# A change to a kernel

A Trainium2 kernel in Tile. Each change is traced through the code before it is run; then its result is given, and at the end why.

## The inputs

From the reference program:

~~~python
D_MODEL = 2048
BATCH = 1
SEQ = 256
DEPTH = 1
DEC_BATCH = 8
DEC_SEQ = 8
PAST_LEN = 2048
PAGE_SIZE = 128
MIX_WIDTH = D_MODEL
M_WIDTH = MIX_WIDTH // 2
M_HEADS = 4
M_DH = M_WIDTH // M_HEADS
G_WIDTH = MIX_WIDTH // 2
G_HEADS = 4
G_DK = G_WIDTH // 2 // G_HEADS
G_DV = G_WIDTH // G_HEADS
G_LOWRANK = 16
GLA_NORMALIZER = 16.0
D_FF = 11 * D_MODEL // 4
CONV_W = 3
CHUNK = 128
EPS = 1e-6
NEG_BIG = -1e30
kernel_name = "hybrid_mlstm_gla_convffn_step"
_drawn_inputs = setup_inputs
def setup_inputs(seed: int = 0) -> dict:
    key = jax.random.key(seed)
    ks = jax.random.split(key, 32)
    n_in = sum(_in_sizes())
    nrm = jax.random.normal
    f32 = jnp.float32
    return {
        "x_prompt": nrm(ks[0], (BATCH, SEQ, D_MODEL), f32),
        "x_sample": nrm(ks[1], (DEC_BATCH, DEC_SEQ, D_MODEL), f32),
        "state_mlstm_C": 0.05 * nrm(ks[2], (DEPTH, DEC_BATCH, M_HEADS, M_DH, M_DH), f32),
        "state_mlstm_n": 0.05 * nrm(ks[3], (DEPTH, DEC_BATCH, M_HEADS, M_DH), f32),
        "state_mlstm_m": nrm(ks[4], (DEPTH, DEC_BATCH, M_HEADS), f32),
        "state_gla_S": 0.05 * nrm(ks[5], (DEPTH, DEC_BATCH, G_HEADS, G_DK, G_DV), f32),
        "state_ffn_conv": nrm(ks[6], (DEPTH, DEC_BATCH, CONV_W - 1, D_FF), f32),
        "w_in": nrm(ks[7], (DEPTH, D_MODEL, n_in), f32) * D_MODEL ** -0.5,
        "mlstm_i_bias": 0.1 * nrm(ks[8], (DEPTH, M_HEADS), f32),
        "mlstm_f_bias": 3.0 + 0.5 * nrm(ks[9], (DEPTH, M_HEADS), f32),
        "gla_alpha_up": nrm(ks[10], (DEPTH, G_LOWRANK, G_HEADS * G_DK), f32) * G_LOWRANK ** -0.5,
        "gla_alpha_bias": 0.01 * nrm(ks[11], (DEPTH, G_HEADS * G_DK), f32),
        "mlstm_head_norm_w": 1.0 + 0.05 * nrm(ks[12], (DEPTH, M_WIDTH), f32),
        "gla_head_norm_w": 1.0 + 0.05 * nrm(ks[13], (DEPTH, G_WIDTH), f32),
        "w_branch_a": nrm(ks[14], (DEPTH, M_WIDTH, D_MODEL), f32) * M_WIDTH ** -0.5,
        "w_branch_b": nrm(ks[15], (DEPTH, G_WIDTH, D_MODEL), f32) * G_WIDTH ** -0.5,
        "w_out": nrm(ks[16], (DEPTH, D_MODEL, D_MODEL), f32) * D_MODEL ** -0.5,
        "norm_mix_w": 1.0 + 0.05 * nrm(ks[17], (DEPTH, D_MODEL), f32),
        "norm_ffn_w": 1.0 + 0.05 * nrm(ks[18], (DEPTH, D_MODEL), f32),
        "ffn_w_up": nrm(ks[19], (DEPTH, D_MODEL, D_FF), f32) * D_MODEL ** -0.5,
        "ffn_w_gate": nrm(ks[20], (DEPTH, D_MODEL, D_FF), f32) * D_MODEL ** -0.5,
        "ffn_conv_w": nrm(ks[21], (DEPTH, CONV_W, D_FF), f32) * CONV_W ** -0.5,
        "ffn_conv_b": 0.01 * nrm(ks[22], (DEPTH, D_FF), f32),
        "ffn_w_down": nrm(ks[23], (DEPTH, D_FF, D_MODEL), f32) * D_FF ** -0.5,
        "final_norm_w": 1.0 + 0.05 * nrm(ks[24], (D_MODEL,), f32),
    }
def setup_inputs(seed=0):
    import zlib
    import numpy as np
    out = dict(_drawn_inputs(seed))
    spreads = {}
    factors = {'gla_alpha_bias': 8.0,
     'mlstm_head_norm_w': 3.758,
     'gla_head_norm_w': 3.235,
     'ffn_conv_b': 8.0}
    for name, (base, spread) in spreads.items():
        noise = np.random.default_rng([zlib.crc32(name.encode()), seed]).standard_normal(out[name].shape)
        drawn = base * np.exp(spread * noise) if base else spread * noise
        out[name] = __import__('jax').numpy.asarray(drawn.astype(out[name].dtype))
    for name, factor in factors.items():
        out[name] = (out[name] * factor).astype(out[name].dtype)
    return out
~~~

## The kernel

This version passes the check below. Parts that the changes do not touch are left out, as marked.

~~~python
from contextlib import ExitStack
import concourse.bass as bass
import concourse.tile as tile
from concourse import mybir
from concourse.masks import make_identity
from concourse._compat import with_exitstack
F32 = mybir.dt.float32
F32R = mybir.dt.float32r
U8 = mybir.dt.uint8
AF = mybir.ActivationFunctionType
ALU = mybir.AluOpType
PSUM = bass.MemoryType.PSUM
P = 128
DM = 2048
NK = DM // P
T = 256
B = 8
S = 8
NS = B * S
N = T + NS
H = 4
DH = 256
DK = 128
DV = 256
DFF = 5632
NF = DFF // P
EPS = 1e-6
RAW = 4
NWARM = 8
BIG = 3.0e38
C_MQ, C_MK, C_MV, C_MO = 0, 1024, 2048, 3072
C_MI, C_MF = 4096, 4100
C_GQ, C_GK, C_GV, C_GR = 4104, 4616, 5128, 6152
C_AL, C_GA, C_GB = 7176, 7192, 9240
TOK = ((0, 128), (128, 128), (256, 64))
@with_exitstack
def step_kernel(ctx: ExitStack, tc: tile.TileContext, a: dict):
    nc = tc.nc
    cp = ctx.enter_context(tc.tile_pool(name="cp", bufs=1))
    tmps = ctx.enter_context(tc.tile_pool(name="tmps", bufs=8))
    ring = ctx.enter_context(tc.tile_pool(name="ring", bufs=3))
    ps = ctx.enter_context(tc.tile_pool(name="ps", bufs=4, space=PSUM))
    def big():
        return ps.tile([P, 512], F32, tag="big", name="big")
    def mx(name="mx"):
        return ps.tile([P, 512], F32, tag="mx", name=name)
    def tmp(name):
        return tmps.tile([P, N], F32, tag="tmp", name=name)
    w_in = a["w_in"][0]
    def weights(src, kc, mc):
        raw = ring.tile([P, kc, mc * P], F32, tag="raw", name="raw", bufs=RAW)
        nc.sync.dma_start(raw, src.rearrange("(k p) c -> p k c", p=P))
        hi = ring.tile([P, kc, mc * P], F32R, tag="wh", name="wh", bufs=3)
        lo = ring.tile([P, kc, mc * P], F32R, tag="wl", name="wl", bufs=3)
        nc.scalar.activation(hi, raw, AF.Copy)
        nc.vector.tensor_tensor(lo, raw, hi.bitcast(F32), op=ALU.subtract)
        return hi, lo
    def mm3(out, wh, wl, xh, xl, first, last):
        nc.tensor.matmul(out, wh, xh, start=first, stop=False)
        nc.tensor.matmul(out, wh, xl, start=False, stop=False)
        nc.tensor.matmul(out, wl, xh, start=False, stop=last)
    def part_product(out, w, c0, k0, nk, xh, xl, parts=None):
        hi, lo = parts or weights(w[k0 * P:(k0 + 4) * P, c0:c0 + 256], 4, 2)
        for m in range(2):
            for kk in range(4):
                k = k0 + kk
                mm3(out[m][:, :N], hi[:, kk, m * P:(m + 1) * P], lo[:, kk, m * P:(m + 1) * P],
                    xh[k], xl[k], k == 0, k == nk - 1)
    def product(w, c0, rows, xh, xl):
        out = [big(), big()]
        for k0 in range(0, rows // P, 4):
            part_product(out, w, c0, k0, rows // P, xh, xl)
        return out
    ident = cp.tile([P, P], F32, name="ident")
    make_identity(nc, ident)
    ones = cp.tile([P, P], F32, name="ones")
    nc.vector.memset(ones, 1.0)
    onesr = cp.tile([P, P], F32R, name="onesr")
    nc.vector.memset(onesr.bitcast(F32), 1.0)
    epsc = cp.tile([P, 1], F32, name="epsc")
    nc.gpsimd.memset(epsc, EPS)
    onec = cp.tile([P, 1], F32, name="onec")
    nc.vector.memset(onec, 1.0)
    mhalf = cp.tile([P, 3], F32, name="mhalf")
    nc.gpsimd.memset(mhalf, -0.5)
    warm = cp.tile([P, 1], F32, name="warm")
# ... lines 87 to 90 left out
    vecT = cp.tile([P, 52], F32, name="vecT")
    cwT = cp.tile([P, 2, 88], F32, name="cwT")
    rstd_bc = cp.tile([P, N], F32, name="rstd_bc")
    ibias = cp.tile([P, 1], F32, name="ibias")
    dram = ctx.enter_context(tc.tile_pool(name="dram", bufs=1, space=bass.MemoryType.DRAM))
    xT_d = [dram.tile([P, 4, N], F32, name=f"xTd{c}") for c in range(4)]
    hH = [cp.tile([P, N], F32R, name=f"hH{k}") for k in range(NK)]
    hL = [cp.tile([P, N], F32R, name=f"hL{k}") for k in range(NK)]
    def pool(name, bufs, side=None):
        p = tc.tile_pool(name=name, bufs=bufs, side=side, reuse_waits="tile")
        return p, p.__enter__()
    mg_pool, mg = pool("mg", 1)
    def evac_scaled(dst, pt, scale):
        nc.vector.scalar_tensor_tensor(dst, pt[:, :N], scale, rstd_bc, op0=ALU.mult, op1=ALU.mult)
    with tc.tile_pool(name="st", bufs=1) as st:
        vrow = st.tile([P, 3, P], F32, name="vrow")
        nmr = st.tile([16, P], F32, name="nmr")
        nc.scalar.dma_start(nmr, a["norm_mix_w"].rearrange("o (k p) -> (o k) p", p=P))
        nmw = st.tile([P, 16], F32, name="nmw")
# ... lines 110 to 112 left out
        xn = st.tile([P, 3, DM], F32, name="xn")
        def x_load(c):
            cs = slice(c * 512, (c + 1) * 512)
            nc.sync.dma_start(xn[:, 0:2, cs], a["x_prompt"][0].rearrange("(b p) c -> p b c", p=P)[:, :, cs])
            nc.sync.dma_start(xn[0:64, 2, cs], a["x_sample"].rearrange("b t c -> (b t) c")[:, cs])
        def x_chunk(c):
            xT = st.tile([P, 4, N], F32, name=f"xT{c}")
# ... lines 120 to 132 left out
        def token_scale():
            junk = st.tile([P, DM], F32, name="junk")
            rs = st.tile([P, 3], F32, name="rs")
# ... lines 136 to 141 left out
            for j, (t0, tn) in enumerate(TOK):
                lh = st.tile([P, P], F32, name=f"lh{j}")
# ... lines 144 to 148 left out
        def first(c0, c):
            return weights(w_in[4 * c * P:4 * (c + 1) * P, c0:c0 + 256], 4, 2)
# ... lines 151 to 166 left out
        gq, gk = (mg.tile([P, 2, N], F32, tag=t, name=t) for t in ("gq", "gk"))
# ... lines 168 to 191 left out
    def cw(j, c):
        return cwT[:, j // 2, (j % 2) * 44 + c:(j % 2) * 44 + c + 1]
    rows_d = dram.tile([4, 456], F32, name="rows")
    hn_d = [dram.tile([P, N], F32, name=f"hn{i}") for i in range(16)]
    with tc.tile_pool(name="mc", bufs=1, reuse_waits="tile") as mc, \
            tc.tile_pool(name="wk", bufs=2, reuse_waits="tile") as wk:
        def w320(name):
            return wk.tile([P, N], F32, tag="w320", name=name, bufs=8)
        def srows(t):
            return t.rearrange("p (q y) -> p q y", q=4)[:, :, 0:16].rearrange("p q (g t) -> p g q t", t=S)
        segmask = mg.tile([P, N], F32, name="segmask")
        nc.gpsimd.memset(segmask, 1.0)
# ... lines 204 to 207 left out
        pmask = mc.tile([P, 448], F32, name="pmask")
        nc.gpsimd.memset(pmask, 0.0)
        for c0 in (0, 256):
            nc.gpsimd.affine_select(pmask[:, c0:c0 + 128], pmask[:, c0:c0 + 128], pattern=[[1, 128]],
                                    compare_op=ALU.is_ge, fill=BIG, base=0, channel_multiplier=-1)
        sm = pmask[0:64, 384:448]
        nc.gpsimd.affine_select(sm, sm, pattern=[[1, 64]], compare_op=ALU.is_ge, fill=BIG, base=0,
                                channel_multiplier=-1)
        sm3 = sm.rearrange("p (b t) -> p b t", t=S)
        nc.gpsimd.affine_select(sm3, sm3, pattern=[[-S, B], [0, S]], compare_op=ALU.is_ge, fill=BIG, base=0,
                                channel_multiplier=1)
        nc.gpsimd.affine_select(sm3, sm3, pattern=[[S, B], [0, S]], compare_op=ALU.is_ge, fill=BIG, base=S - 1,
                                channel_multiplier=-1)
        i16 = mc.tile([P, 16], F32, name="i16")
        nc.gpsimd.memset(i16, 1.0)
        nc.gpsimd.affine_select(i16, i16, pattern=[[-S, 16]], compare_op=ALU.is_ge, fill=0.0, base=0,
                                channel_multiplier=1)
        nc.gpsimd.affine_select(i16, i16, pattern=[[S, 16]], compare_op=ALU.is_ge, fill=0.0, base=S - 1,
                                channel_multiplier=-1)
        nc.gpsimd.tensor_tensor(i16[:, 0:8], i16[:, 0:8], i16[:, 8:16], op=ALU.add)
        bm = mc.tile([P, 4], F32, name="bm")
        nc.gpsimd.tensor_tensor(bm, i16[:, 0:4], i16[:, 4:8], op=ALU.add)
        qz = mc.tile([P, 2, 272], F32, name="qz")
        nc.gpsimd.memset(qz, 0.0)
        qzv = qz.rearrange("p d (g x) -> p d g x", x=136)[:, :, :, 0:128].rearrange("p d g (q y) -> p d g q y", y=32)
        lvl = {}
        lvl_f = mg.tile([P, 64], F32, name="lvl_f")
        for h in (64, 32, 16, 8, 4, 2, 1):
            nb = 64 // h
            lv3 = lvl_f.rearrange("p (b t) -> p b t", t=h)
            nc.gpsimd.memset(lvl_f, 1.0)
            nc.gpsimd.affine_select(lv3, lv3, pattern=[[-2 * h, nb], [0, h]], compare_op=ALU.is_ge, fill=0.0,
                                    base=0, channel_multiplier=1)
            nc.gpsimd.affine_select(lv3, lv3, pattern=[[2 * h, nb], [0, h]], compare_op=ALU.is_ge, fill=0.0,
                                    base=h - 1, channel_multiplier=-1)
            m8 = mg.tile([P, 2, 64], U8, name=f"lvl{h}")
            nc.gpsimd.tensor_copy(m8[:, 0], lvl_f)
            nc.gpsimd.tensor_copy(m8[:, 1], lvl_f)
            lvl[h] = m8
        dg8 = mg.tile([P, 2, P], U8, name="dg8")
        nc.gpsimd.tensor_copy(dg8[:, 0], ident)
        nc.gpsimd.tensor_copy(dg8[:, 1], ident)
        alup = mc.tile([P, 512], F32R, name="alup")
        galS = mc.tile([P, N], F32R, name="galS")
        alur = wk.tile([P, 512], F32, tag="AT", name="alur")
# ... lines 253 to 259 left out
        mp9 = mc.tile([4, 9], F32, name="mp9")
# ... lines 261 to 264 left out
        n0T = mc.tile([P, 2, 32], F32, name="n0T")
# ... lines 266 to 269 left out
        graw = ring.tile([P, NK, 24], F32, tag="raw", name="graw", bufs=RAW)
# ... lines 271 to 274 left out
        for k0 in range(0, NK, 8):
            raw = graw[:, k0:k0 + 8]
            hi = ring.tile([P, 8, P], F32R, tag="wh", name="wh", bufs=3)
            lo = ring.tile([P, 8, P], F32R, tag="wl", name="wl", bufs=3)
# ... lines 279 to 287 left out
        galT = mg.tile([P, N], F32, name="galT")
# ... lines 289 to 297 left out
        gb5 = mg.tile([P, 5, N], F32, name="gb5")
# ... lines 299 to 320 left out
        gw = mc.tile([96, N], F32, name="gw")
# ... lines 322 to 328 left out
        R1 = wk.tile([P, 512], F32, tag="AT", name="R1")[0:4, 0:456]
# ... lines 330 to 342 left out
        me = mc.tile([4, 9], F32, name="me")
        nc.vector.tensor_copy(me[:, 0:1], mr[:, T - 1:T])
        nc.vector.tensor_copy(me[:, 1:9].unsqueeze(2), mrs[:, :, S - 1:S])
        nc.gpsimd.dma_start(a["o_m_p"][0].rearrange("o h -> h o"), me[:, 0:1])
        nc.gpsimd.dma_start(a["o_m_s"][0].rearrange("b h -> h b"), me[:, 1:9])
        dr = R1[:, N + 64:N + 72]
        nc.vector.tensor_tensor(dr.unsqueeze(2), mp9[:, 1:9].unsqueeze(2), M4s[:, :, S - 1:S], op=ALU.subtract)
        nc.scalar.activation(dr, dr, AF.Exp)
        we = w320("we")[0:4]
        nc.vector.tensor_tensor(we[:, 0:T], gw[0:4, 0:T], M4[:, T - 1:T].broadcast_to([4, T]), op=ALU.subtract)
        nc.vector.tensor_tensor(we[:, T:].rearrange("p (b t) -> p b t", t=S),
                                gw[0:4, T:].rearrange("p (b t) -> p b t", t=S),
                                M4s[:, :, S - 1:S].broadcast_to([4, B, S]), op=ALU.subtract)
        nc.scalar.activation(gw[32:36, 0:T], we[:, 0:T], AF.Exp)
        nc.scalar.activation(R1[:, N + 72:N + 136], we[:, T:], AF.Exp)
        pc = mx("mx6")
        for j, (t0, tn) in enumerate(TOK):
            nc.tensor.transpose(pc[:tn, j * 96:(j + 1) * 96], gw[:, t0:t0 + tn], ident[0:96, 0:96])
        nc.tensor.transpose(pc[:, 384:388], rp, ident[0:4, 0:4])
        cols = mc.tile([P, 3, 96], F32, name="cols")
        nc.vector.tensor_copy(cols[:, 0:2], pc[:, 0:192].rearrange("p (j c) -> p j c", j=2))
        nc.vector.tensor_copy(cols[0:64, 2], pc[0:64, 192:288])
        nc.vector.tensor_copy(cols[:, 2, 64:68], pc[:, 384:388])
        nc.gpsimd.dma_start(rows_d, R1)
        nT = mc.tile([P, 2, 36], F32, name="nT")
        asp = mc.tile([P, 2, P], F32R, name="asp")
        nc.gpsimd.memset(asp.bitcast(F32), 0.0)
        vH, vL, vs = (mc.tile([P, 2, 264], F32R, name=t)[:, :, 0:258] for t in ("vH", "vL", "vs"))
        for t, one in ((vH, 1.0), (vL, 0.0), (vs[0:64], 1.0), (vs[64:128], 0.0)):
            nc.gpsimd.memset(t[:, :, 256:258].bitcast(F32), one)
        def proj2(tag, c0, scale):
            t = (wk if tag == "v" else mg).tile([P, 2, N], F32, tag=tag, name=tag, bufs=1)
            for m, pt in enumerate(product(w_in, c0, DM, hH, hL)):
                evac_scaled(t[:, m], pt, scale)
            return t
        def proj1(dst, c0, scale):
            pt = big()
            for k0 in (0, 8):
                hi, lo = weights(w_in[k0 * P:(k0 + 8) * P, c0:c0 + P], 8, 1)
                for kk in range(8):
                    k = k0 + kk
                    mm3(pt[:, :N], hi[:, kk], lo[:, kk], hH[k], hL[k], k == 0, k == NK - 1)
            evac_scaled(dst, pt, scale)
        def quads(name):
            t = w320(name)[:, 0:256]
            return t, t.rearrange("p (g r x) -> p g r x", g=2, r=4)
        def tok4(t):
            return t.rearrange("p (g x) -> p g x", g=2).unsqueeze(2).broadcast_to([P, 2, 4, 32])
        def natural(src):
            pa = mx("mx7")
            for j in range(2):
                for m in range(2):
                    nc.tensor.transpose(pa[:, j * 256 + m * P:j * 256 + (m + 1) * P], src[:, m, j * P:(j + 1) * P], ident)
            return pa
        def values(v):
            pb = mx("mx8")
            for m in range(2):
                vr, vr4 = quads("vr")
                nc.gpsimd.tensor_copy(vr4, tok4(v[:, m, T:]))
                for g in range(2):
                    nc.tensor.transpose(pb[:, g * 256 + m * P:g * 256 + (m + 1) * P], vr[:, g * P:(g + 1) * P], ident)
            pa = natural(v)
            pav = pa.rearrange("p (j e) -> p j e", j=2)
            nc.scalar.activation(vH[:, :, 0:256], pav, AF.Copy)
            nc.vector.tensor_tensor(vL[:, :, 0:256], pav, vH[:, :, 0:256].bitcast(F32), op=ALU.subtract)
            pbv = pb.rearrange("p (g e) -> p g e", g=2)
            nc.scalar.activation(vs[:, :, 0:256], pbv, AF.Copy)
            nc.vector.tensor_tensor(vs[64:128, :, 0:256], pbv[64:128], vs[64:128, :, 0:256].bitcast(F32), op=ALU.subtract)
            return vH, vL
        def sample_values(pi, A, w):
            for g in range(2):
                Ag = A[32 * g:32 * g + 32, 32 * g:32 * g + 32].rearrange("p (q t) -> p q t", t=S)
                def quad(r):
                    return asp[32 * r:32 * r + 32, g].rearrange("p (q y) -> p q y", q=4)[:, :, 8 * g:8 * g + 8]
                for r in (g, g + 2):
                    nc.scalar.activation(quad(r), Ag, AF.Copy)
                for r in (1 - g, 3 - g):
                    nc.vector.tensor_tensor(quad(r), Ag, quad(g).bitcast(F32), op=ALU.subtract)
            for g in range(2):
                nc.tensor.matmul(pi[:, 0:w], asp[:, g], vs[:, g, 0:w], start=False, stop=(g == 1))
        def numerators(name, A, vn, w):
            vH, vL = vn
            AH = wk.tile([P, 384], F32R, tag="AH", name="AH", bufs=1)
            AL = wk.tile([P, 384], F32R, tag="AL", name="AL", bufs=1)
            nc.scalar.activation(AH, A[:, 0:384], AF.Copy)
            nc.vector.tensor_tensor(AL, A[:, 0:384], AH.bitcast(F32), op=ALU.subtract)
            for blocks in (((0, 0),), ((0, P), (1, T))):
                po = mx(name)
                terms = [(x[:, c:c + P], v[:, j, 0:w]) for j, c in blocks for x, v in ((AH, vH), (AH, vL), (AL, vH))]
                for i, (x, v) in enumerate(terms):
                    nc.tensor.matmul(po[:, 0:w], x, v, start=(i == 0), stop=(i == len(terms) - 1))
                yield po
        def normed(po, wcols, i0, floor=None):
            sc = wk.tile([P, 3, 4], F32, tag="sc", name="sc")
# ... lines 437 to 442 left out
            for j in range(3):
                sq = w320("sq")[:, 0:256]
                nc.scalar.activation(sq, po[j][:, 0:256], AF.Square, accum_out=sc[:, j, 0:1],
                                     **(dict(scale=sc[:, j, 1:2]) if floor else {}))
            nc.vector.tensor_scalar(ss, ss, 1.0 / 256, EPS, op0=ALU.mult, op1=ALU.add)
            nc.gpsimd.tensor_tensor(ss, ss, mhalf, op=ALU.pow)
            if floor:
                nc.vector.tensor_tensor(ss, ss, rr, op=ALU.mult)
            hs = wk.tile([P, 3, 256], F32, tag="hs", name="hs", bufs=1)
            for j in range(3):
                if j < 2:
                    nc.scalar.activation(hs[:, j], po[j][:, 0:256], AF.Copy, scale=sc[:, j, 0:1])
                else:
                    nc.vector.tensor_scalar(hs[:, j], po[j][:, 0:256], sc[:, j, 0:1], None, op0=ALU.mult)
            for m in range(2):
                pt = mx("mx9")
                for j in range(3):
                    nc.tensor.transpose(pt[:, j * P:(j + 1) * P], hs[:, j, m * P:(m + 1) * P], ident)
                hn = w320("hn")
                nc.vector.tensor_scalar(hn[:, 0:T], pt[:, 0:T], wcols[:, m:m + 1], None, op0=ALU.mult)
# ... lines 463 to 465 left out
        def outer(out, kn, vn, w):
            for j in range(2):
                for i, (k_, v_) in enumerate(((kn[0], vn[0]), (kn[0], vn[1]), (kn[1], vn[0]))):
                    nc.tensor.matmul(out, k_[:, j], v_[:, j, 0:w], start=(i == 0 and j == 0), stop=(i == 2 and j == 1))
        def stacked(src, w):
            ks = wk.tile([P, 512], F32R, tag="ks", name="ks", bufs=1)
            nc.scalar.activation(ks[:, 0:w], src, AF.Copy)
            for r in (32, 96):
                nc.vector.tensor_tensor(ks[r:r + 32, 0:w], src[r:r + 32], ks[r:r + 32, 0:w].bitcast(F32), op=ALU.subtract)
            return ks[:, 0:w].bitcast(F32)
        def inter(qs, state, w):
            nd = qs.shape[1]
            for d in range(nd):
                nc.vector.tensor_copy(qzv[:, d, :, :, 0:S], qs[:, d].rearrange("p (g q t) -> p g q t", g=2, q=4))
            pi = mx("mxi")
            for g in range(2):
                for d in range(nd):
                    for r in range(4):
                        c0 = (4 * g + r) * 32
                        nc.tensor.matmul(pi[32 * r:32 * r + 32, 0:w], qz[:, d, c0:c0 + 32], state(4 * g + r, d),
                                         start=(g == 0 and d == 0), stop=False)
            return pi
        def gla_head(h, q, k, v):
            st0 = wk.tile([P, B, DV + 4], F32, tag="state", name="S0", bufs=3)[:, :, 0:DV]
            nc.sync.dma_start(st0, a["state_gla_S"][0, :, h].rearrange("b d e -> d b e"))
            vn = values(v)
            b = gb[h]
            AT = wk.tile([P, 512], F32, tag="AT", name="AT")
# ... lines 494 to 496 left out
            pr = wk.tile([P, 2, N], F32R, tag="kH", name="pr", bufs=1).rearrange("p d n -> p (d n)")[:, 0:480].bitcast(F32)
# ... lines 498 to 504 left out
            prH, prL = (wk.tile([P, 2, N], F32R, tag=t, name="pr" + t, bufs=1).rearrange("p d n -> p (d n)")[:, 0:480]
# ... lines 506 to 522 left out
                def view(t):
                    return t[:, :w].rearrange("p (b x t) -> p b x t", x=2, t=hh)
# ... lines 525 to 554 left out
            qe = wk.tile([P, 1, 64], F32, tag="qe", name="qe", bufs=1)
# ... lines 556 to 560 left out
            kd = w320("kd")
            nc.vector.tensor_tensor(kd[:, 0:T], b[:, T - 1:T].broadcast_to([P, T]), b[:, 0:T], op=ALU.subtract)
            nc.vector.tensor_tensor(kd[:, T:].rearrange("p (b t) -> p b t", t=S),
                                    bs[:, :, S - 1:S].broadcast_to([P, B, S]), bs, op=ALU.subtract)
            nc.scalar.activation(kd, kd, AF.Exp, scale=1.0 / 16)
            nc.vector.tensor_tensor(kd[:, 0:T], kd[:, 0:T], k[:, 0:T], op=ALU.mult)
            kr, kr4 = quads("kr")
            nc.vector.tensor_tensor(kr4, tok4(kd[:, T:]), tok4(k[:, T:]), op=ALU.mult)
            ebe = wk.tile([P, B], F32, tag="ebe", name="ebe")
            nc.scalar.activation(ebe.unsqueeze(2), bs[:, :, S - 1:S], AF.Exp, scale=1.0 / 16)
            pk = mx("mx14")
            for j in range(2):
                nc.tensor.transpose(pk[:, j * P:(j + 1) * P], kd[:, j * P:(j + 1) * P], ident)
                nc.tensor.transpose(pk[:, T + j * P:T + (j + 1) * P], kr[:, j * P:(j + 1) * P], ident)
            kH, kL = (wk.tile([P, 2, 256], F32R, tag=t, name=t, bufs=1)[:, :, 0:P] for t in ("knH", "knL"))
            pkv = pk[:, 0:256].rearrange("p (j d) -> p j d", j=2)
            nc.scalar.activation(kH, pkv, AF.Copy)
            nc.vector.tensor_tensor(kL, pkv, kH.bitcast(F32), op=ALU.subtract)
            ks = stacked(pk[:, 256:512], 256)
            pS = mx("mx15")
            outer(pS[:, 0:256], (kH, kL), vn, 256)
            sp = wk.tile([P, 512], F32, tag="AT", name="sp")
            nc.scalar.copy(sp[:, 0:256], pS[:, 0:256])
            nc.gpsimd.dma_start(a["o_S_p"][0, 0, h], sp[:, 0:256])
            for b0 in range(0, B, 4):
                km = wk.tile([P, 512], F32R, tag="km", name="km")
                kmv = km.rearrange("p (b d) -> p b d", b=4)
                nc.vector.tensor_tensor(kmv, ks[:, 32 * b0:32 * b0 + P].unsqueeze(1).broadcast_to([P, 4, P]),
                                        bm.unsqueeze(2).broadcast_to([P, 4, P]), op=ALU.mult)
                for i in range(0, 4, 2):
                    pS = mx("mx16")
                    for ii in range(2):
                        nc.tensor.matmul(pS[:, ii * 256:(ii + 1) * 256], kmv[:, i + ii], vs[:, b0 // 4, 0:256],
                                         start=True, stop=True)
                    for ii in range(2):
                        bb = b0 + i + ii
                        nc.vector.scalar_tensor_tensor(st0[:, bb], st0[:, bb], ebe[:, bb:bb + 1],
                                                       pS[:, ii * 256:(ii + 1) * 256], op0=ALU.mult, op1=ALU.add)
            nc.gpsimd.dma_start(a["o_S_s"][0, :, h].rearrange("b d e -> d b e"), st0)
        def mlstm_head(h, q, k, v):
            c0t = []
            for half in range(2):
                t = wk.tile([P, 4, 2, DH + 4], F32, tag="state", name="C0", bufs=3)
                for bb in range(4):
                    nc.sync.dma_start(t[:, bb, :, 0:DH], a["state_mlstm_C"][0, half * 4 + bb, h].rearrange("(c p) e -> p c e", p=P))
                c0t.append(t)
            vn = values(v)
            pa = natural(k)
            kH, kL = (wk.tile([P, 2, 256], F32R, tag=t, name=t, bufs=1) for t in ("knH", "knL"))
            for j in range(2):
                paj, wj = pa[:, j * 256:(j + 1) * 256], cols[:, j, 32 + h:33 + h]
                nc.scalar.activation(kH[:, j], paj, AF.Copy, scale=wj)
                nc.vector.scalar_tensor_tensor(kL[:, j], paj, wj, kH[:, j].bitcast(F32), op0=ALU.mult, op1=ALU.subtract)
            qp, kp = ([wk.tile([P, 2, N], F32R, tag=t + i, name=t + i, bufs=1) for i in "HL"] for t in ("q", "k"))
            for parts, t in ((qp, q), (kp, k)):
                nc.scalar.activation(parts[0], t, AF.Copy)
                nc.vector.tensor_tensor(parts[1], t, parts[0].bitcast(F32), op=ALU.subtract)
            bc = wk.tile([P, 456], F32, tag="bc", name="bc", bufs=1)
            nc.gpsimd.dma_start(bc, rows_d[h:h + 1].broadcast_to([P, 456]))
            D = wk.tile([P, 512], F32, tag="AT", name="D")
            nc.vector.scalar_tensor_tensor(D[:, 0:T], bc[:, 0:T], cols[:, 0, h:h + 1], pmask[:, 0:T],
# ... lines 622 to 624 left out
            nc.vector.scalar_tensor_tensor(D[0:64, 384:448], bc[0:64, T:N], cols[0:64, 2, h:h + 1],
                                           pmask[0:64, 384:448], op0=ALU.subtract, op1=ALU.max)
            nc.scalar.activation(D[:, 0:384], D[:, 0:384], AF.Exp, scale=-1.0)
            nc.scalar.activation(D[0:64, 384:448], D[0:64, 384:448], AF.Exp, scale=-1.0)
            qi = wk.tile([P, 2, 64], F32, tag="qi", name="qi", bufs=1)
            nc.vector.tensor_tensor(qi, q[:, :, T:], bc[:, N:N + 64].unsqueeze(1).broadcast_to([P, 2, 64]), op=ALU.mult)
            dec = wk.tile([P, B], F32, tag="dec", name="dec")
            nc.vector.tensor_copy(dec, bc[:, N + 64:N + 72])
            n0h = n0T.rearrange("p d (b h) -> p d b h", h=H)[:, :, :, h]
            for half in range(2):
                for c in (DH, DH + 1):
                    nc.gpsimd.tensor_copy(c0t[half][:, :, :, c], n0h[:, :, 4 * half:4 * half + 4].rearrange("p d b -> p b d"))
            n1 = nT[:, :, 4:36].rearrange("p d (b h) -> p d b h", h=H)[:, :, :, h]
            nc.vector.tensor_tensor(n1, n0h, dec.unsqueeze(1).broadcast_to([P, 2, B]), op=ALU.mult)
            pk = mx("mx14")
            for d in range(2):
                kr, kr4 = quads("kr")
                nc.vector.tensor_tensor(kr4, tok4(k[:, d, T:]), tok4(bc[:, N + 72:N + 136]), op=ALU.mult)
                for g in range(2):
                    nc.tensor.transpose(pk[:, g * 256 + d * P:g * 256 + (d + 1) * P], kr[:, g * P:(g + 1) * P], ident)
                ksum = wk.tile([P, B], F32, tag="ksum", name="ksum")
                nc.vector.tensor_reduce(ksum.rearrange("p (g b) -> p g b", g=2),
                                        kr4[:, :, 0].rearrange("p g (b t) -> p g b t", t=S),
                                        axis=mybir.AxisListType.X, op=ALU.add)
                nc.vector.tensor_tensor(n1[:, d], n1[:, d], ksum, op=ALU.add)
            ks = stacked(pk, 512)
            pi = inter(qi, lambda b, d: c0t[b // 4][:, b % 4, d, 0:DH + 2], DH + 2)
            pS = mx("mx18")
            for d in range(2):
                for i, (kx, qx) in enumerate(((kp[0], qp[0]), (kp[0], qp[1]), (kp[1], qp[0]))):
                    end = d == 1 and i == 2
                    nc.tensor.matmul(pS[:, 0:T], kx[:, d, 0:P], qx[:, d, 0:T], start=(d == 0 and i == 0), stop=False)
                    nc.tensor.matmul(pS[0:64, 384:448], kx[:, d, T:N], qx[:, d, T:N], start=False, stop=False)
                    nc.tensor.matmul(pS[:, T:384], kx[:, d, P:T], qx[:, d, P:T], start=False, stop=end)
            nc.vector.tensor_tensor(D[:, 0:384], D[:, 0:384], pS[:, 0:384], op=ALU.mult)
            nc.vector.tensor_tensor(D[0:64, 384:448], D[0:64, 384:448], pS[0:64, 384:448], op=ALU.mult)
            sample_values(pi, D[0:64, 384:448], DH + 2)
            normed(list(numerators("mx21", D, vn, DH + 2)) + [pi], mhw[:, 2 * h:2 * h + 2], 2 * h,
                   lambda j: cols[:, j, 64 + h:65 + h])
            co = wk.tile([P, 512], F32, tag="AT", name="co")
            for d in range(2):
                pC = mx("mx22")
                outer(pC[:, 0:258], [t[:, :, d * P:(d + 1) * P] for t in (kH, kL)], vn, 258)
                nc.scalar.copy(co[:, d * 256:(d + 1) * 256], pC[:, 0:256])
                nc.scalar.copy(nT[:, d, h:h + 1], pC[:, 256:257])
            nc.gpsimd.dma_start(a["o_C_p"][0, 0, h].rearrange("(c p) e -> p c e", p=P),
                                co.rearrange("p (c e) -> p c e", c=2))
            for b0 in range(0, B, 2):
                km = wk.tile([P, 512], F32R, tag="km", name="km")
                kmv = km.rearrange("p (b d) -> p b d", b=2)
                nc.vector.tensor_tensor(kmv,
                                        ks[:, 256 * (b0 // 4):256 * (b0 // 4) + 256].unsqueeze(1).broadcast_to([P, 2, DH]),
                                        bm[:, b0 % 4:b0 % 4 + 2].unsqueeze(2).broadcast_to([P, 2, DH]), op=ALU.mult)
                for i in range(2):
                    bb = b0 + i
                    pC = mx("mx24")
                    for d in range(2):
                        nc.tensor.matmul(pC[:, d * 256:(d + 1) * 256], kmv[:, i, d * P:(d + 1) * P],
                                         vs[:, b0 // 4, 0:256], start=True, stop=True)
                    cf = c0t[bb // 4][:, bb % 4, :, 0:DH]
                    nc.vector.scalar_tensor_tensor(cf, cf, dec[:, bb:bb + 1], pC.rearrange("p (c e) -> p c e", c=2),
                                                   op0=ALU.mult, op1=ALU.add)
                    nc.gpsimd.dma_start(a["o_C_s"][0, bb, h].rearrange("(c p) e -> p c e", p=P), cf)
        for h in range(H):
            if h == 2:
                gq, gk = (mg.tile([P, 2, N], F32, tag=t, name=t) for t in ("gq", "gk"))
# ... lines 691 to 695 left out
            mq = proj2("q", C_MQ + 256 * h, 1.0)
            mk = proj2("k", C_MK + 256 * h, DH ** -0.5)
            mv = proj2("v", C_MV + 256 * h, 1.0)
            mlstm_head(h, mq, mk, mv)
        pN = mx("mx23")
        for d in range(2):
            nc.tensor.transpose(pN[0:36, d * P:(d + 1) * P], nT[:, d], ident)
        nout = w320("nout")[0:36, 0:DH]
        nc.vector.tensor_copy(nout, pN[0:36, 0:256])
        nc.gpsimd.dma_start(a["o_n_p"][0, 0], nout[0:4])
# ... lines 706 to 708 left out
    for i, tag in enumerate(("gq", "gk", "q", "k"), 8):
        y2 = mg.tile([P, 2, N], F32R, tag=tag, name=f"y{i}", bufs=1)
        yH[i], yL[i] = y2[:, 0], y2[:, 1]
    for i in (12, 13, 14, 15, 0, 1, 2, 3, 4, 5, 6, 7):
        yH[i] = yp.tile([P, N], F32R, name=f"yH{i}")
        yL[i] = yp.tile([P, N], F32R, name=f"yL{i}")
    def split(dH, dL, src):
        nc.scalar.activation(dH, src, AF.Copy)
        nc.vector.tensor_tensor(dL, src, dH.bitcast(F32), op=ALU.subtract)
    for br, c0 in ((1, C_GR), (0, C_MO)):
        for j in range(4):
            for m, pt in enumerate(product(w_in, c0 + 256 * j, DM, hH, hL)):
                i = br * 8 + 2 * j + m
                g = tmps.tile([P, N], F32, tag="gg", name="g", bufs=2)
# ... lines 723 to 727 left out
                hn = tmps.tile([P, N], F32, tag="hn", name="hn", bufs=2)
# ... lines 729 to 732 left out
    mH = [mp.tile([P, N], F32R, name=f"mH{i}") for i in range(16)]
    mL = [mp.tile([P, N], F32R, name=f"mL{i}") for i in range(16)]
# ... lines 735 to 754 left out
    x2 = [xp.tile([P, N], F32, name=f"x2_{k}") for k in range(NK)]
    for k in range(NK):
        nc.gpsimd.dma_start(x2[k], xT_d[k // 4][:, k % 4])
    rstd2 = xp.tile([P, N], F32, name="rstd2")
    sacc = xp.tile([P, N], F32, name="sacc")
# ... lines 760 to 775 left out
    nc.scalar.activation(rstd2, rstd2, AF.Exp, scale=-0.5)
    m_pool.__exit__(None, None, None)
    f_pool, fp = pool("fp", 1)
    conv0 = fp.tile([P, 704], F32, name="conv0")
    conv1 = fp.tile([P, 18, NF], F32, name="conv1")
    c0src = a["state_ffn_conv"][0].rearrange("b j (c p) -> (b j c) p", p=P)
    with tc.tile_pool(name="c0", bufs=2, side="right", reuse_waits="tile") as c0p:
        for i in range(6):
            r0, rn = i * P, min(P, 704 - i * P)
            cr = c0p.tile([P, P], F32, tag="cr", name="cr")
# ... lines 786 to 793 left out
    yn = yo.tile([P, 3, DM], F32, name="yn")
    rs = yo.tile([P, 3], F32, name="rsf")
    nc.gpsimd.memset(rs, 1.0)
    sacc = yo.tile([P, N], F32, name="saccf")
    pf = mx("mx27")
    wu, wg, wd = a["ffn_w_up"][0], a["ffn_w_gate"][0], a["ffn_w_down"][0]
    LU = T + 2 + B * (S + 2)
    for p0 in range(0, NF, 8):
        pn = min(8, NF - p0)
        aH, aL = [], []
        for c0 in range(p0, p0 + pn, 2):
            gel = []
            for m, pt in enumerate(product(wu, c0 * P, DM, hH, hL)):
                c = c0 + m
                u = tp.tile([P, LU], F32, tag="u", name="u")
# ... lines 809 to 816 left out
                uc = tp.tile([P, LU], F32, tag="uc", name="uc")
# ... lines 818 to 823 left out
            for m, pt in enumerate(product(wg, c0 * P, DM, hH, hL)):
# ... lines 825 to 830 left out
                xh = ap.tile([P, N], F32R, tag="aH", name="aH")
                xl = ap.tile([P, N], F32R, tag="aL", name="aL")
# ... lines 833 to 835 left out
        if p0 + pn == NF:
            cv = conv1.rearrange("p r c -> p (r c)")
            for i in range(7):
# ... lines 839 to 841 left out
                ct = tp.tile([P, P], F32, tag="ct", name="ct")
# ... lines 843 to 887 left out
TCKW = dict(schedule_with_timeline_sim=True)
_INS = ["x_prompt", "x_sample", "state_mlstm_C", "state_mlstm_n", "state_mlstm_m", "state_gla_S",
# ... lines 890 to 893 left out
_OUTS = [("o_y_p", (1, T, DM)), ("o_y_s", (B, S, DM)),
# ... lines 895 to 898 left out
def kernel(**inputs):
# ... lines 900 to 904 left out
    for name in _INS:
        arrays["in_" + name] = np.ascontiguousarray(inputs[name])
        a[name] = nc.dram_tensor("in_" + name, arrays["in_" + name].shape, F32, kind="ExternalInput").ap()
    for name, shape in _OUTS:
        a[name] = nc.dram_tensor(name, shape, F32, kind="ExternalOutput").ap()
# ... lines 910 to 914 left out
~~~

## The check

Each version is built for the chip and then run in the instruction-level simulator with its race detector on. The run must end, and the outputs must be finite and agree with the reference within bounds. A version can fail by a data race, a semaphore race, a deadlock, NaN or inf, wrong values, a read of memory that it has not written, or a refusal by the build. The simulator fills memory that was never written with NaN and refuses most reads of bytes that still belong to an earlier tile. Tile gives a tile its slot at its first write; tiles of one tag take their slots in the order in which the code first writes them, while other ready work may be reordered; a deadlock over slots is found when the kernel is built.

## Change 1, to the kernel above

~~~diff
--- before.py
+++ after.py
@@ -218,15 +218,20 @@
                                 channel_multiplier=1)
         nc.gpsimd.affine_select(sm3, sm3, pattern=[[S, B], [0, S]], compare_op=ALU.is_ge, fill=BIG, base=S - 1,
                                 channel_multiplier=-1)
-        i16 = mc.tile([P, 16], F32, name="i16")
-        nc.gpsimd.memset(i16, 1.0)
-        nc.gpsimd.affine_select(i16, i16, pattern=[[-S, 16]], compare_op=ALU.is_ge, fill=0.0, base=0,
-                                channel_multiplier=1)
-        nc.gpsimd.affine_select(i16, i16, pattern=[[S, 16]], compare_op=ALU.is_ge, fill=0.0, base=S - 1,
-                                channel_multiplier=-1)
-        nc.gpsimd.tensor_tensor(i16[:, 0:8], i16[:, 0:8], i16[:, 8:16], op=ALU.add)
-        bm = mc.tile([P, 4], F32, name="bm")
-        nc.gpsimd.tensor_tensor(bm, i16[:, 0:4], i16[:, 4:8], op=ALU.add)
+        part = mc.tile([P, 4], F32, name="part")
+        sel = mc.tile([P, 5], F32, name="sel")
+        p16 = mc.tile([P, 16], F32, name="p16")
+        nc.vector.tensor_reduce(p16, ident.rearrange("p (c t) -> p c t", t=S), axis=mybir.AxisListType.X, op=ALU.add)
+        nc.vector.tensor_reduce(part, p16.rearrange("p (q r) -> p r q", q=4), axis=mybir.AxisListType.X, op=ALU.add)
+        nc.vector.tensor_tensor(sel[:, 4:5], part[:, 0:1], part[:, 2:3], op=ALU.add)
+        nc.vector.tensor_tensor(sel[:, 2:3], sel[:, 4:5], part[:, 1:2], op=ALU.subtract)
+        nc.vector.tensor_tensor(sel[:, 0:1], part[:, 0:1], part[:, 1:2], op=ALU.add)
+        nc.vector.tensor_tensor(sel[:, 0:1], sel[:, 0:1], part[:, 2:3], op=ALU.subtract)
+        nc.vector.tensor_copy(sel[:, 1:2], part[:, 2:3])
+        nc.vector.tensor_copy(sel[:, 3:4], part[:, 1:2])
+        put = mc.tile([64, 2, P], F32, name="put")
+        nc.vector.tensor_copy(put.rearrange("p g (q r t) -> p (g q) r t", q=4, r=4),
+                              ident[0:64, 0:64].rearrange("p (b t) -> p b t", t=S).unsqueeze(2).broadcast_to([64, B, 4, S]))
         qz = mc.tile([P, 2, 272], F32, name="qz")
         nc.gpsimd.memset(qz, 0.0)
         qzv = qz.rearrange("p d (g x) -> p d g x", x=136)[:, :, :, 0:128].rearrange("p d g (q y) -> p d g q y", y=32)
@@ -365,11 +370,13 @@
         nc.vector.tensor_copy(cols[:, 2, 64:68], pc[:, 384:388])
         nc.gpsimd.dma_start(rows_d, R1)
         nT = mc.tile([P, 2, 36], F32, name="nT")
-        asp = mc.tile([P, 2, P], F32R, name="asp")
+        asp = mc.tile([P, 272], F32R, name="asp")
         nc.gpsimd.memset(asp.bitcast(F32), 0.0)
+        aspv = asp.rearrange("p (g x) -> p g x", x=136)[:, :, 0:128].rearrange("p g (q y) -> p g q y", y=32)[:, :, :, 0:S]
         vH, vL, vs = (mc.tile([P, 2, 264], F32R, name=t)[:, :, 0:258] for t in ("vH", "vL", "vs"))
-        for t, one in ((vH, 1.0), (vL, 0.0), (vs[0:64], 1.0), (vs[64:128], 0.0)):
+        for t, one in ((vH, 1.0), (vL, 0.0)):
             nc.gpsimd.memset(t[:, :, 256:258].bitcast(F32), one)
+        nc.vector.tensor_copy(vs[:, :, 256:258], sel[:, 4:5].unsqueeze(2).broadcast_to([P, 2, 2]))
         def proj2(tag, c0, scale):
             t = (wk if tag == "v" else mg).tile([P, 2, N], F32, tag=tag, name=tag, bufs=1)
             for m, pt in enumerate(product(w_in, c0, DM, hH, hL)):
@@ -385,9 +392,12 @@
             evac_scaled(dst, pt, scale)
         def quads(name):
             t = w320(name)[:, 0:256]
-            return t, t.rearrange("p (g r x) -> p g r x", g=2, r=4)
+            return t, t.rearrange("p (b r x) -> p b r x", b=B, r=4)
         def tok4(t):
-            return t.rearrange("p (g x) -> p g x", g=2).unsqueeze(2).broadcast_to([P, 2, 4, 32])
+            return t.rearrange("p (b x) -> p b x", x=S).unsqueeze(2).broadcast_to([P, B, 4, S])
+        def stack(dst, src, c):
+            nc.scalar.activation(dst, src, AF.Copy, scale=sel[:, c:c + 1])
+            nc.vector.scalar_tensor_tensor(dst, src, sel[:, c + 1:c + 2], dst.bitcast(F32), op0=ALU.mult, op1=ALU.add)
         def natural(src):
             pa = mx("mx7")
             for j in range(2):
@@ -406,20 +416,16 @@
             nc.scalar.activation(vH[:, :, 0:256], pav, AF.Copy)
             nc.vector.tensor_tensor(vL[:, :, 0:256], pav, vH[:, :, 0:256].bitcast(F32), op=ALU.subtract)
             pbv = pb.rearrange("p (g e) -> p g e", g=2)
-            nc.scalar.activation(vs[:, :, 0:256], pbv, AF.Copy)
-            nc.vector.tensor_tensor(vs[64:128, :, 0:256], pbv[64:128], vs[64:128, :, 0:256].bitcast(F32), op=ALU.subtract)
+            stack(vs[:, :, 0:256], pbv, 2)
             return vH, vL
         def sample_values(pi, A, w):
+            pe = mx("mx30")
             for g in range(2):
-                Ag = A[32 * g:32 * g + 32, 32 * g:32 * g + 32].rearrange("p (q t) -> p q t", t=S)
-                def quad(r):
-                    return asp[32 * r:32 * r + 32, g].rearrange("p (q y) -> p q y", q=4)[:, :, 8 * g:8 * g + 8]
-                for r in (g, g + 2):
-                    nc.scalar.activation(quad(r), Ag, AF.Copy)
-                for r in (1 - g, 3 - g):
-                    nc.vector.tensor_tensor(quad(r), Ag, quad(g).bitcast(F32), op=ALU.subtract)
+                nc.tensor.matmul(pe[:, 32 * g:32 * g + 32], put[:, g], A[:, 32 * g:32 * g + 32], start=True, stop=True)
             for g in range(2):
-                nc.tensor.matmul(pi[:, 0:w], asp[:, g], vs[:, g, 0:w], start=False, stop=(g == 1))
+                stack(aspv[:, g], pe[:, 32 * g:32 * g + 32].rearrange("p (q t) -> p q t", q=4), 0)
+            for g in range(2):
+                nc.tensor.matmul(pi[:, 0:w], asp[:, g * P:(g + 1) * P], vs[:, g, 0:w], start=False, stop=(g == 1))
         def numerators(name, A, vn, w):
             vH, vL = vn
             AH = wk.tile([P, 384], F32R, tag="AH", name="AH", bufs=1)
@@ -469,10 +475,8 @@
                     nc.tensor.matmul(out, k_[:, j], v_[:, j, 0:w], start=(i == 0 and j == 0), stop=(i == 2 and j == 1))
         def stacked(src, w):
             ks = wk.tile([P, 512], F32R, tag="ks", name="ks", bufs=1)
-            nc.scalar.activation(ks[:, 0:w], src, AF.Copy)
-            for r in (32, 96):
-                nc.vector.tensor_tensor(ks[r:r + 32, 0:w], src[r:r + 32], ks[r:r + 32, 0:w].bitcast(F32), op=ALU.subtract)
-            return ks[:, 0:w].bitcast(F32)
+            stack(ks[:, 0:w], src, 0)
+            return ks
         def inter(qs, state, w):
             nd = qs.shape[1]
             for d in range(nd):
@@ -582,20 +586,17 @@
             sp = wk.tile([P, 512], F32, tag="AT", name="sp")
             nc.scalar.copy(sp[:, 0:256], pS[:, 0:256])
             nc.gpsimd.dma_start(a["o_S_p"][0, 0, h], sp[:, 0:256])
-            for b0 in range(0, B, 4):
-                km = wk.tile([P, 512], F32R, tag="km", name="km")
-                kmv = km.rearrange("p (b d) -> p b d", b=4)
-                nc.vector.tensor_tensor(kmv, ks[:, 32 * b0:32 * b0 + P].unsqueeze(1).broadcast_to([P, 4, P]),
-                                        bm.unsqueeze(2).broadcast_to([P, 4, P]), op=ALU.mult)
-                for i in range(0, 4, 2):
-                    pS = mx("mx16")
-                    for ii in range(2):
-                        nc.tensor.matmul(pS[:, ii * 256:(ii + 1) * 256], kmv[:, i + ii], vs[:, b0 // 4, 0:256],
-                                         start=True, stop=True)
-                    for ii in range(2):
-                        bb = b0 + i + ii
-                        nc.vector.scalar_tensor_tensor(st0[:, bb], st0[:, bb], ebe[:, bb:bb + 1],
-                                                       pS[:, ii * 256:(ii + 1) * 256], op0=ALU.mult, op1=ALU.add)
+            for g in range(2):
+                pS = [mx("mx16"), mx("mx16")]
+                for q in (0, 2, 1, 3):
+                    r = slice(32 * q, 32 * q + 32)
+                    nc.tensor.matmul(pS[q // 2][:, (q % 2) * 256:(q % 2) * 256 + 256], ks[r, g * P:(g + 1) * P], vs[r, g, 0:256],
+                                     start=True, stop=True)
+                for q in range(4):
+                    bb = 4 * g + q
+                    nc.vector.scalar_tensor_tensor(st0[:, bb], st0[:, bb], ebe[:, bb:bb + 1],
+                                                   pS[q // 2][:, (q % 2) * 256:(q % 2) * 256 + 256],
+                                                   op0=ALU.mult, op1=ALU.add)
             nc.gpsimd.dma_start(a["o_S_s"][0, :, h].rearrange("b d e -> d b e"), st0)
         def mlstm_head(h, q, k, v):
             c0t = []
@@ -643,9 +644,7 @@
                 for g in range(2):
                     nc.tensor.transpose(pk[:, g * 256 + d * P:g * 256 + (d + 1) * P], kr[:, g * P:(g + 1) * P], ident)
                 ksum = wk.tile([P, B], F32, tag="ksum", name="ksum")
-                nc.vector.tensor_reduce(ksum.rearrange("p (g b) -> p g b", g=2),
-                                        kr4[:, :, 0].rearrange("p g (b t) -> p g b t", t=S),
-                                        axis=mybir.AxisListType.X, op=ALU.add)
+                nc.vector.tensor_reduce(ksum, kr4[:, :, 0], axis=mybir.AxisListType.X, op=ALU.add)
                 nc.vector.tensor_tensor(n1[:, d], n1[:, d], ksum, op=ALU.add)
             ks = stacked(pk, 512)
             pi = inter(qi, lambda b, d: c0t[b // 4][:, b % 4, d, 0:DH + 2], DH + 2)
@@ -670,19 +669,16 @@
             nc.gpsimd.dma_start(a["o_C_p"][0, 0, h].rearrange("(c p) e -> p c e", p=P),
                                 co.rearrange("p (c e) -> p c e", c=2))
             for b0 in range(0, B, 2):
-                km = wk.tile([P, 512], F32R, tag="km", name="km")
-                kmv = km.rearrange("p (b d) -> p b d", b=2)
-                nc.vector.tensor_tensor(kmv,
-                                        ks[:, 256 * (b0 // 4):256 * (b0 // 4) + 256].unsqueeze(1).broadcast_to([P, 2, DH]),
-                                        bm[:, b0 % 4:b0 % 4 + 2].unsqueeze(2).broadcast_to([P, 2, DH]), op=ALU.mult)
+                pC = [mx("mx24"), mx("mx24")]
+                for d in range(2):
+                    for i in range(2):
+                        g, r = b0 // 4, slice(32 * ((b0 + i) % 4), 32 * ((b0 + i) % 4) + 32)
+                        nc.tensor.matmul(pC[i][:, d * 256:(d + 1) * 256], ks[r, g * 256 + d * P:g * 256 + (d + 1) * P],
+                                         vs[r, g, 0:256], start=True, stop=True)
                 for i in range(2):
                     bb = b0 + i
-                    pC = mx("mx24")
-                    for d in range(2):
-                        nc.tensor.matmul(pC[:, d * 256:(d + 1) * 256], kmv[:, i, d * P:(d + 1) * P],
-                                         vs[:, b0 // 4, 0:256], start=True, stop=True)
                     cf = c0t[bb // 4][:, bb % 4, :, 0:DH]
-                    nc.vector.scalar_tensor_tensor(cf, cf, dec[:, bb:bb + 1], pC.rearrange("p (c e) -> p c e", c=2),
+                    nc.vector.scalar_tensor_tensor(cf, cf, dec[:, bb:bb + 1], pC[i].rearrange("p (c e) -> p c e", c=2),
                                                    op0=ALU.mult, op1=ALU.add)
                     nc.gpsimd.dma_start(a["o_C_s"][0, bb, h].rearrange("(c p) e -> p c e", p=P), cf)
         for h in range(H):
~~~

### Trace

1. Hunks in diff order.
- H1: `i16`, `bm` go; `part` [128,4], `sel` [128,5], `p16` [128,16], `put` [64,2,128] come in `mc`, built on VectorE from `ident`.
- H2: `asp` becomes [128,272] F32R with view `aspv`; `vs[:, :, 256:258]` is filled from `sel[:, 4:5]`.
- H3: `quads` and `tok4` change from (g r x) to (b r x); new `stack` (ScalarE Copy with scale, then VectorE `scalar_tensor_tensor`).
- H4: `vs` is written by `stack`; `sample_values` adds PSUM tile `pe` (tag mx) and a matmul with `put`.
- H5: `stacked` uses `stack` and returns F32R `ks`.
- H6: `gla_head` drops `km`; two `pS` tiles (tag mx), four K=32 matmuls per g, order (0, 2, 1, 3).
- H7: `ksum` reduces `kr4[:, :, 0]`.
- H8: `mlstm_head` drops `km`; two `pC` tiles, K=32 matmuls.

2. H1. `p16[p,c]` = 1 for c = p//8. The view "p (q r) -> p r q" with q=4 sums over q, so `part[p,r]` = 1 for r = (p//8)%4, written r0 to r3.
- sel4 = r0+r2; sel2 = r0+r2-r1; sel0 = r0+r1-r2; sel1 = r2; sel3 = r1.
- All five columns are written before any read; `sel[:, 4:5]` precedes its use for `sel[:, 2:3]`.
- `put[p,g,(q r t)]` = 1 for p = 32g+8q+t, over 8×4×8 = 256 elements, the whole tile.

3. `stack`. Does the split into high and low parts survive? The ScalarE step writes round(c0·x), the VectorE step writes c1·x + dst.
- c=0 (k and A): r0 gives H; r1 gives H; r2 gives x - H = L; r3 gives 0.
- c=2 (v): r0 gives H; r1 gives L; r2 gives H; r3 gives 0.
- The sum over r is HH + HL + LH, the three terms of `mm3`.
- `scalar_tensor_tensor` has one PSUM tensor input (`src`) and one SBUF input; scalar and `dst` start at partition 0. The ones column is sel4 = (1,0,1,0), and at r3 the partner is 0, so the count column gives H + L.

4. H3, H7. A `vr` column is 32b+8r+t; block g holds b = 4g..4g+3, so after the transpose partition 32q+8r+t holds batch 4g+q. Here (p//8)%4 = r, which matches `sel`. `kr4[:, :, 0]` is [128,8,8]; reducing X gives [128,8], the shape of `ksum`. `srows` and the lines left out of `gla_head` and `normed` are not judged.

5. H2, H4. `pe[(q r t), 32g+c]` = A[32g+8q+t, 32g+c]. In `mlstm_head`, `A` is `D[0:64, 384:448]`, at partition 0 with 64 rows like `put`, and written by `D[0:64, 384:448] * pS[...]`.
- Both matmuls use the same rows 0 to 63, with `start=True` on disjoint columns; nothing accumulates, so the second clear costs only bits.
- `aspv[:, g, q, t]` is column 136g+32q+t: g=0 gives 0, 32, 64, 96; g=1 gives 136, 168, 200, 232. Inside `asp[:, 128:256]` the latter are 8+32q+t, the same placement as `qzv` gives `pi`. The remaining columns keep the memset zero.
- `pi` accumulates in its own bank; `pe` is a different live tile, so its `first_mm` leaves the bits of `pi` alone.

6. Slots of tag mx (`bufs=4`). Does `pe` starve the tag? In `mlstm_head` the order is `pk`, `pi`, `pS` (mx18), `pe`, two `po`, then `pt`. `pk` frees after `stacked`, `pS` after the two multiplies into `D`, `pe` after the two `stack` calls, none of which needs a later mx tile. Live at `normed`: `pi`, two `po`, one `pt` = 4, as before. H6 and H8 hold two tiles at a time. No cycle arises in the printed lines.

7. H8. For b0=0 the matmuls issue as: pC[0] cols 0:256 rows 0:32; pC[1] cols 0:256 rows 32:64; pC[0] cols 256:512 rows 0:32; pC[1] cols 256:512 rows 32:64. For b0=2 the rows are 64:96 and 96:128; for b0=6, g=1 with rows 64:96 and 96:128. Each tile is written by a single row tile, and two live tiles never share a bank. A reused slot is reached only after the VectorE read of its former tile, which waited on the earlier matmuls. `ks[r, ...]` and `vs[r, ...]` start at the same partition, 0, 32, 64 or 96, as the Trainium skill (TensorE: Matmul & The Clock Gate) requires of a tile position. Columns reach 1·256+128+128 = 512, inside `ks`. This hunk holds.

8. H6. A `pS` tile is [128,512] fp32, 2 KiB per partition, one bank. For g=0:
- q=0: `pS[0]` cols 0:256, rows 0:32.
- q=2: `pS[1]` cols 0:256, rows 64:96.
- q=1: `pS[0]` cols 256:512, rows 32:64.
- q=3: `pS[1]` cols 256:512, rows 96:128.

Each output has M=128, so it covers all four quadrants of its bank. g=1 repeats the pattern with `ks[r, 128:256]`. The values are right: batch 4g+q lands where the `scalar_tensor_tensor` for `bb` reads it.

Does anything keep q=0 and q=1 apart in the bank of `pS[0]`? They are TensorE writes from different row tiles into one bank and the same quadrants. The Trainium skill (PSUM — Partial Sum Buffer) states that different row tiles may not access one bank at the same time, that software must synchronise them, and that such a pair raised the collision error on trn2. The Trainium skill (TensorE: Matmul & The Clock Gate) states that matmuls on distinct row groups run concurrently, starting a few ns apart. The q=2 matmul in between sits on a third row group, so it does not hold q=1 back for the 256 columns q=0 streams. The columns are disjoint, and Tile gives two TensorE instructions queue order only. All reads come in the later `for q in range(4)` loop, so no VectorE wait falls between the writes. The removed code used K=128 matmuls, one row tile, where queue order was enough. The pairs (q=0, q=1) and (q=2, q=3) are unordered bank conflicts.

9. Space. `put` adds 1024 bytes per partition, `p16`, `part`, `sel` a few hundred, `asp` 64; tag `km` (2 × 2048 bytes) leaves the printed code. The total does not grow.

10. Weighing. The arithmetic, the first writes and the slot counts close in steps 2 to 7. The new operand forms are legal by the printed lines, so a refusal at build is a lesser risk. Step 8 stays open: every call of `gla_head` issues two row tiles into one PSUM bank with nothing but issue order between them, for both g. The forecast is a PSUM bank conflict reported as a data race at the first `gla_head`, on the q=1 matmul into `pS[0]`.

Verdict before the run: it fails with a data race (chance of passing: 17 in 100).

### Result

The version failed with a data race.

~~~text
PsumBankConflict: PSUM bank conflict (core 0): PE WRITE(mx16_1207) and the earlier PE WRITE(mx16_1207) both use PSUM bank 0, partitions 0-31, and nothing orders them: the earlier instruction is PE instruction #784 and engine PE is only synchronized with PE instructions through #753. PSUM collision: two Tensor Engine matmuls from different row tiles (stationary operands at SBUF partitions 0 and 32, tiling mode 32x128) write the same PSUM bank quadrant (partitions 0-127 and 0-127) without ordering. The PE array runs different row tiles of one tiling mode concurrently; on trn2 this is NRT error 1004 (PSUM_COLLISION) at 4 or more fp32 columns per matmul and silently wrong sums at 1-2 columns.
Prior Instruction I-1209 :  PE Matmult wait:S[DVE_49]>=197 out=[dt.float32@mx16_1207_set:[[512, 128], [1, 256]]] in=[dt.float32r@vs_855_set:[[528, 32], [1, 256]], dt.float32r@ks_1194_set:[[512, 32], [1, 128]]] start_tensor_calc=True stop_tensor_calc=True tile_size=(32, 128) tile_position=(0, 0) 
Current Instruction I-1211 :  PE Matmult out=[dt.float32@mx16_1207_set+256:[[512, 128], [1, 256]]] in=[dt.float32r@vs_855_set+16896:[[528, 32], [1, 256]], dt.float32r@ks_1194_set+16384:[[512, 32], [1, 128]]] start_tensor_calc=True stop_tensor_calc=True tile_size=(32, 128) tile_position=(32, 0)  update:S[PE_49]+=4
~~~

## Trying a fix

Step 8 found it: I-1209 is q=0 at row tile (0, 0), I-1211 is q=1 at (32, 0), output offset +256 of the same `mx16_1207`; PE is synchronized only through #753, short of #784. A repair must give each bank one row tile, as the `pC` tiles have.

~~~diff
--- before.py
+++ after.py
@@ -587,15 +587,17 @@
             nc.scalar.copy(sp[:, 0:256], pS[:, 0:256])
             nc.gpsimd.dma_start(a["o_S_p"][0, 0, h], sp[:, 0:256])
-            for g in range(2):
+            for q0 in (0, 2):
                 pS = [mx("mx16"), mx("mx16")]
-                for q in (0, 2, 1, 3):
-                    r = slice(32 * q, 32 * q + 32)
-                    nc.tensor.matmul(pS[q // 2][:, (q % 2) * 256:(q % 2) * 256 + 256], ks[r, g * P:(g + 1) * P], vs[r, g, 0:256],
-                                     start=True, stop=True)
-                for q in range(4):
-                    bb = 4 * g + q
-                    nc.vector.scalar_tensor_tensor(st0[:, bb], st0[:, bb], ebe[:, bb:bb + 1],
-                                                   pS[q // 2][:, (q % 2) * 256:(q % 2) * 256 + 256],
-                                                   op0=ALU.mult, op1=ALU.add)
+                for g in range(2):
+                    for i in range(2):
+                        r = slice(32 * (q0 + i), 32 * (q0 + i) + 32)
+                        nc.tensor.matmul(pS[i][:, g * 256:(g + 1) * 256], ks[r, g * P:(g + 1) * P], vs[r, g, 0:256],
+                                         start=True, stop=True)
+                for i in range(2):
+                    for g in range(2):
+                        bb = 4 * g + q0 + i
+                        nc.vector.scalar_tensor_tensor(st0[:, bb], st0[:, bb], ebe[:, bb:bb + 1],
+                                                       pS[i][:, g * 256:(g + 1) * 256],
+                                                       op0=ALU.mult, op1=ALU.add)
             nc.gpsimd.dma_start(a["o_S_s"][0, :, h].rearrange("b d e -> d b e"), st0)
         def mlstm_head(h, q, k, v):
~~~

Each `pS` tile now holds both g halves of one q, so one row tile writes its bank, and queue order suffices there. Batch `4 * g + q0 + i` still reads its own product. Two mx tiles are held at a time, as before, and no space is added. A reused slot waits for VectorE's reads. The remaining risk is a fault behind the first one, in `sample_values` or the wiring of `mlstm_head`. Chance of passing: 85 in 100.

The patched version passed the check.

The run confirms the repair in the simulator (the patched version was not run on a chip). It cures the fault: one row tile per `pS` tile. "must give each bank one row tile" is too strong: a wait between the two writes would also serve. Given up is the order (0, 2, 1, 3), with four row tiles issued for one g; matmuls issued one after the other still go to separate banks. "A reused slot waits for VectorE's reads" is too narrow: it waits for every read of its former tile, ScalarE's too, such as `nc.scalar.copy(sp[:, 0:256], pS[:, 0:256])` of the `mx15` tile. The printed lines show no other place to mend.

## Why change 1 failed

The rule comes from the message and agrees with the PSUM page that step 8 names: different row tiles may not access one bank at the same time, and software must synchronise them. The earlier kernel also put two matmuls in one `mx16` tile, but both used all 128 rows of `kmv` and `vs`, one row tile, where queue order suffices.

On a chip the failing version would be harmed too: that page reports error 1004 for such writes at 4 or more fp32 columns, and these have 256 (this kernel on a chip: not run).

The trace in hindsight. The forecast was right, and step 8 decided it. At least two statements are false. Step 9 has "`p16`, `part`, `sel` a few hundred"; (16+4+5)×4 is 100 bytes per partition, and the conclusion stands. Step 2 has "All five columns are written before any read"; `sel[:, 4:5]` is read for `sel[:, 2:3]` before the other columns are written, which is harmless, since each column is written before its own first read.

Step 7 names only VectorE's read of a slot's former tile, which is too narrow: the `mx22` tiles are read by ScalarE, and the conclusion stands. Step 6 listed the order of mx tiles for `mlstm_head` only, and from `pk` on, without the `pb` and the two `pa` tiles before it; of `gla_head` it counted just the loop of H6, and step 4 left the omitted lines of `gla_head` and `normed` unjudged. The failing version was built, which settles the refusal doubt of step 10. The patched version keeps the lines that steps 3, 4, 5 and 7 judge, and it passed with them. The second pair, q=2 and q=3 in `pS[1]`, was not reported; the patched version gives each its own tile.

To carry over. When a change replaces full-height matmuls by matmuls on row slices of the operands, list for each PSUM tile the start partitions of the matmuls that write it; two different row tiles of one tiling mode in one bank and quadrant need separate tiles, or a wait or an explicit drain between the writes, even at disjoint columns.
